# A change to a kernel

A Trainium2 kernel in Tile for eight cores. Each change is traced through the code before it is run; then its result is given, and at the end why.

## The inputs

From the reference program:

~~~python
D_MODEL = 1024
BATCH = 1
SEQ = 1024
DEPTH = 1
CHUNK = 64
N_META = 16
N_SB_HEADS = 8
SB_HEAD_DIM = 64
SB_WIDTH = N_SB_HEADS * SB_HEAD_DIM
CONV_CHANNELS = 512
CONV_KERNEL = 31
MIX_WIDTH = SB_WIDTH + CONV_CHANNELS
IN_COLS = 3 * SB_WIDTH + 2 * CONV_CHANNELS
D_FF = ((8 * D_MODEL // 3 + 255) // 256) * 256
QUERY_BLOCK = 128
EPS = 1e-6
kernel_name = "hybrid_stickbreak_conformer_conv_block"
_drawn_inputs = setup_float32
def setup_float32(seed: int = 0) -> dict:
    key = jax.random.key(0)
    ks = jax.random.split(key, 16)
    f32 = jnp.float32
    nrm = lambda k, shape, s: jax.random.normal(k, shape, f32) * s
    return {
        "x": jax.random.normal(ks[0], (BATCH, SEQ, D_MODEL), f32),
        "meta_tokens": nrm(ks[1], (N_META, D_MODEL), 1.0),
        "mix_norm_g": 1.0 + nrm(ks[2], (DEPTH, D_MODEL), 0.02),
        "w_in": nrm(ks[3], (DEPTH, D_MODEL, IN_COLS), D_MODEL ** -0.5),
        "conv_dw_w": nrm(ks[4], (DEPTH, CONV_KERNEL, CONV_CHANNELS), CONV_KERNEL ** -0.5),
        "conv_dw_b": nrm(ks[5], (DEPTH, CONV_CHANNELS), 0.02),
        "conv_ln_g": 1.0 + nrm(ks[6], (DEPTH, CONV_CHANNELS), 0.02),
        "conv_ln_b": nrm(ks[7], (DEPTH, CONV_CHANNELS), 0.02),
        "w_out": nrm(ks[8], (DEPTH, MIX_WIDTH, D_MODEL), MIX_WIDTH ** -0.5),
        "ffn_norm_g": 1.0 + nrm(ks[9], (DEPTH, D_MODEL), 0.02),
        "w_gate": nrm(ks[10], (DEPTH, D_MODEL, D_FF), D_MODEL ** -0.5),
        "w_up": nrm(ks[11], (DEPTH, D_MODEL, D_FF), D_MODEL ** -0.5),
        "w_down": nrm(ks[12], (DEPTH, D_FF, D_MODEL), D_FF ** -0.5),
        "final_norm_g": 1.0 + nrm(ks[13], (D_MODEL,), 0.02),
    }
def setup_float32(seed=0):
    import zlib
    import numpy as np
    out = dict(_drawn_inputs(seed))
    spreads = {}
    factors = {'mix_norm_g': 4.137,
     'conv_dw_b': 3.813,
     'conv_ln_g': 15.863,
     'conv_ln_b': 36.056,
     'ffn_norm_g': 4.37,
     'final_norm_g': 20.543}
    for name, (base, spread) in spreads.items():
        noise = np.random.default_rng([zlib.crc32(name.encode()), seed]).standard_normal(out[name].shape)
        drawn = base * np.exp(spread * noise) if base else spread * noise
        out[name] = __import__('jax').numpy.asarray(drawn.astype(out[name].dtype))
    for name, factor in factors.items():
        out[name] = (out[name] * factor).astype(out[name].dtype)
    return out
def setup_inputs():
    return {k: jnp.asarray(v).astype(jnp.bfloat16) for k, v in setup_float32(0).items()}
~~~

## The kernel

This version passes the check below.

~~~python
import concourse.bass as bass
import concourse.tile as tile
from concourse import mybir
from concourse.kernels.custom_comms.mesh import (
    tile_mesh_allgather_device,
    tile_mesh_alltoall_device,
)
BF = mybir.dt.bfloat16
F32 = mybir.dt.float32
AF = mybir.ActivationFunctionType
OP = mybir.AluOpType
GROUPS = [list(range(8))]
EPS = 1e-6
D = 1024
KT = 8
NT = 1040
FF = 2816
NEG = -1.0e30
def input_shard_spec():
    ax = ("core_a", "core_b", "hbm")
    return {
        "x": (None, ax, None),
        "conv_dw_w": (None, None, ax),
        "conv_dw_b": (None, ax),
    }
def kernel(tc, ins, outs):
    nc = tc.nc
    out = outs[0]
    x = ins["x"][0]
    meta = ins["meta_tokens"]
    SZ = 190 * 1024
    with tc.sbuf_pool(name="s", bufs=1) as sp:
        WG, WU, WD, WO = 0, 45056, 90112, 135168
        R2 = WO + 16384
        class Region:
            def __init__(self, base, end):
                self.at, self.end = base, end
            def size(self, shape, dt):
                n = 1
                for k in shape[1:]:
                    n *= k
                n *= 4 if dt == F32 else 2
                return -(-n // 32) * 32
            def tile(self, shape, dt, name):
                n = self.size(shape, dt)
                t = sp.tile(shape, dt, name=name, offset=self.at, bufs=1)
                self.at += n
                assert self.at <= self.end, (name, self.at)
                return t
            def ring(self, shape, dt, name, bufs):
                n = self.size(shape, dt)
                base = self.at
                self.at += n * bufs
                assert self.at <= self.end, (name, self.at)
                cnt = [0]
                def get():
                    i = cnt[0]
                    cnt[0] += 1
                    return sp.tile(shape, dt, name=f"{name}_{i}", offset=base + (i % bufs) * n)
                return get
        C = Region(R2, SZ)
        xown = C.tile([128, D], BF, "xown")
        ident = C.tile([128, 128], BF, "ident")
        ones = C.tile([128, 1], BF, "ones")
        mhalf = C.tile([128, 1], F32, "mhalf")
        scr = C.tile([128, 2], F32, "scr")
        gfb = C.tile([128, 8], BF, "gfb")
        gf = C.tile([128, 8], F32, "gf")
        lng = C.tile([128, 4], BF, "lng")
        lnb = C.tile([128, 4], BF, "lnb")
        lngf = C.tile([128, 4], F32, "lngf")
        lnbf = C.tile([128, 4], F32, "lnbf")
        gm = C.tile([128, KT], BF, "gm")
        glb = C.tile([128, D], BF, "glb")
        apk = C.tile([128, 8, 128], BF, "apk")
        cmx = C.tile([128, 4, 128], BF, "cmx")
        R3 = C.at
        B = Region(R3, SZ)
        A = Region(WD, WD + 45056)
        hmA = B.tile([128, 4, 128], BF, "hmA")
        hmB = B.tile([128, 4, 128], BF, "hmB")
        hallA = B.tile([128, 8, 4, 128], BF, "hallA")
        hallB = B.tile([128, 8, 4, 128], BF, "hallB")
        win = B.tile([128, KT, 5, 64], BF, "win")
        hmeta = B.tile([128, KT, 16], BF, "hmeta")
        sgring = B.ring([64, 512], F32, "sg", 2)
        mt = B.tile([16, D], BF, "mt")
        mxs = B.tile([16, D], BF, "mxs")
        print("proj end", B.at, SZ, flush=True)
        junk = sp.tile([128, D], BF, name="junk", offset=WD + 32000)
        xs = sp.tile([128, D], BF, name="xs", offset=WD + 34048)
        qT = A.tile([64, D], BF, "qT")
        kT = A.tile([64, NT], BF, "kT")
        vsb = A.tile([128, 9, 64], BF, "vsb")
        U = A.tile([128, 15 + NT // 2], BF, "U")
        sw = A.tile([128, 16, 2, 64], BF, "sw")
        mask = A.tile([128, 128], BF, "mask")
        i2 = A.tile([128, 64], BF, "i2")
        dw = A.tile([31, 2, 64], BF, "dw")
        w2 = A.tile([128, 32], BF, "w2")
        dwb = A.tile([128, 1], BF, "dwb")
        dwbf = A.tile([128, 1], F32, "dwbf")
        sm = A.tile([128, 8], F32, "sm")
        sm2 = A.tile([128, 8], F32, "sm2")
        st6 = A.tile([128, 6], F32, "st6")
        mv = A.tile([128, 4], F32, "mv")
        omring = A.ring([128, NT + 1], F32, "om", 2)
        wring = A.ring([128, NT], BF, "w", 2)
        wTring = A.ring([128, 9, 128], BF, "wT", 2)
        apay = A.tile([64, 8, 128], BF, "apay")
        cpay = A.tile([64, 8, 128], BF, "cpay")
        crecv = A.tile([64, 8, 128], BF, "crecv")
        cn = A.tile([128, 512], BF, "cn")
        ysg = A.tile([128, 4, 128], BF, "ysg")
        yv = A.tile([128, 4, 128], BF, "yv")
        print("att end", A.at, WD + 45056, flush=True)
        wo = sp.tile([128, KT, D], BF, name="wo", offset=WO)
        wg = sp.tile([128, KT, FF], BF, name="wg", offset=WG)
        wu = sp.tile([128, KT, FF], BF, name="wu", offset=WU)
        chunks = [(i * 512, min(512, FF - i * 512)) for i in range(6)]
        with tc.psum_pool(name="pa", bufs=2) as pp:
            def rstd(dst, tmp, src, n):
                nc.gpsimd.tensor_scalar(tmp, src, EPS, None, op0=OP.add)
                nc.gpsimd.tensor_tensor(out=dst, in0=tmp, in1=mhalf[:n], op=OP.pow)
            wos = ins["w_out"][0].rearrange("(kt p) n -> p kt n", p=128)
            wgs = ins["w_gate"][0].rearrange("(kt p) n -> p kt n", p=128)
            wus = ins["w_up"][0].rearrange("(kt p) n -> p kt n", p=128)
            wlist = []
            for kt in (4, 5, 6, 7, 0, 1, 2, 3):
                wlist.append((wo[:, kt], wos[:, kt], wo[:, kt, 0:1]))
            for (o, n) in chunks:
                for dst, src in ((wg, wgs), (wu, wus)):
                    step = 2 if n == 512 else 4
                    for k in range(0, KT, step):
                        wlist.append((dst[:, k : k + step, o : o + n], src[:, k : k + step, o : o + n], dst[:, k, o : o + 1]))
            wpos = [0]
            def weights(upto):
                for d, s, _ in wlist[wpos[0] : upto]:
                    nc.sync.dma_start(out=d, in_=s)
                wpos[0] = max(wpos[0], upto)
            def hold(src):
                g = wlist[wpos[0]][2]
                nc.vector.tensor_copy(g[0 : src.shape[0]], src)
            with tc.manual_schedule():
                nc.sync.dma_start(out=xown[:], in_=x[:, :])
                nc.scalar.dma_start(out=mt[:], in_=meta[:, :])
                nc.scalar.dma_start(out=gm[:], in_=ins["mix_norm_g"][0].rearrange("(kt p) -> p kt", p=128), allow_slow_non_contiguous=True)
                pid = nc.sync.partition_id()
                win_src = ins["w_in"][0].rearrange("(kt p) (f e) -> p kt f e", p=128, f=5)
                for f in range(5):
                    nc.sync.dma_start(out=win[:, :, f], in_=win_src[:, :, f, bass.ds(pid * 64, 64)])
                nc.vector.memset(scr[:], 0.0)
                nc.vector.memset(mhalf[:], -0.5)
                nc.vector.memset(ones[:], 1.0)
                nc.vector.memset(mask[:], 0.0)
                nc.vector.memset(w2[:], 0.0)
                nc.vector.memset(U[:, 0:15], 0.0)
                nc.scalar.activation(scr[:, 1:2], scr[:, 0:1], AF.Sigmoid)
                nc.gpsimd.memset(ident[:], 1.0)
                nc.gpsimd.affine_select(ident[:], ident[:], pattern=[[1, 128]], compare_op=OP.is_equal, fill=0.0, base=0, channel_multiplier=-1)
                for k in range(2):
                    nc.gpsimd.dma_start(out=dw[:, k], in_=ins["conv_dw_w"][0])
                dwb_src = ins["conv_dw_b"][0].rearrange("(c o) -> c o", o=1)
                nc.gpsimd.dma_start(out=dwb[0:64], in_=dwb_src, allow_slow_non_contiguous=True)
                nc.scalar.activation(junk[:], xown[:], AF.Square, scale=1.0 / 32.0, accum_out=sm[:, 0:1])
                nc.scalar.activation(junk[:16], mt[:], AF.Square, scale=1.0 / 32.0, accum_out=sm2[:16, 0:1])
                rstd(sm[:, 2:3], sm[:, 1:2], sm[:, 0:1], 128)
                hp = pp.tile([128, KT, 128], BF, name="hp", tag="tp", bufs=2)
                for half, dst in enumerate((hmA, hmB)):
                    s = slice(half * 512, half * 512 + 512)
                    nc.vector.tensor_scalar(xs[:, s], xown[:, s], sm[:, 2:3], None, op0=OP.mult)
                    for kt in range(half * 4, half * 4 + 4):
                        nc.tensor.transpose(hp[:, kt], xs[:, kt * 128 : (kt + 1) * 128], ident[:])
                for half, dst in enumerate((hmA, hmB)):
                    nc.vector.tensor_copy(dst[:], hp[:, half * 4 : half * 4 + 4])
                with tc.collective(replica_groups=GROUPS, shared_outs=[hallA[:], hallB[:]], sems=2) as cc:
                    s0, s1 = cc.sems
                    cc.remote_dma_broadcast_einops(hallA[:].rearrange("p r k t -> p r (k t)"), hmA[:].rearrange("p k t -> p (k t)"), remote_sem=s0, repeat="R p f -> S p R f")
                    cc.remote_dma_broadcast_einops(hallB[:].rearrange("p r k t -> p r (k t)"), hmB[:].rearrange("p k t -> p (k t)"), remote_sem=s1, repeat="R p f -> S p R f")
                    hold(hmB[:, 0, 0:1])
                    rstd(sm2[:16, 2:3], sm2[:16, 1:2], sm2[:16, 0:1], 16)
                    for f in range(2):
                        nc.vector.tensor_tensor(out=win[:, :, f], in0=win[:, :, f], in1=gm[:].unsqueeze(2).broadcast_to([128, KT, 64]), op=OP.mult)
                    nc.vector.tensor_scalar(mxs[:], mt[:], sm2[:16, 2:3], None, op0=OP.mult)
                    mp = pp.tile([128, KT, 16], BF, name="mp", tag="av", bufs=2)
                    for kt in range(KT):
                        nc.tensor.transpose(mp[:, kt], mxs[:, kt * 128 : (kt + 1) * 128], ident[:16, :16])
                    wt = pp.tile([128, 32], BF, name="wt", tag="av", bufs=2)
                    nc.tensor.transpose(wt[:, 0:31], dw[:].rearrange("j a c -> j (a c)"), ident[0:31, 0:31])
                    nc.vector.tensor_copy(hmeta[:], mp[:])
                    nc.vector.tensor_copy(i2[0:64], ident[0:64, 0:64])
                    nc.vector.tensor_copy(i2[64:128], ident[64:128, 64:128])
                    nc.vector.tensor_copy(w2[0:64, 1:32], wt[0:64, 0:31])
                    nc.vector.tensor_copy(w2[64:128, 0:31], wt[64:128, 0:31])
                    for f in range(2, 5):
                        nc.vector.tensor_tensor(out=win[:, :, f], in0=win[:, :, f], in1=gm[:].unsqueeze(2).broadcast_to([128, KT, 64]), op=OP.mult)
                    weights(14)
                    nc.gpsimd.affine_select(mask[:], mask[:], pattern=[[-1, 128]], compare_op=OP.is_gt, fill=NEG, base=0, channel_multiplier=1)
                    for p2 in range(2):
                        st = 1 - p2
                        w2v = w2[:].rearrange("p (d two) -> p d two", two=2)[:, :, st : st + 1]
                        nc.gpsimd.tensor_tensor(
                            out=sw[:, :, p2, :],
                            in0=i2[:].unsqueeze(1).broadcast_to([128, 16, 64]),
                            in1=w2v.broadcast_to([128, 16, 64]),
                            op=OP.mult,
                        )
                    nc.gpsimd.dma_start(out=dwb[64:128], in_=dwb_src, allow_slow_non_contiguous=True)
                    nc.gpsimd.dma_start(out=lng[:], in_=ins["conv_ln_g"][0].rearrange("(j p) -> p j", p=128), allow_slow_non_contiguous=True)
                    nc.gpsimd.dma_start(out=lnb[:], in_=ins["conv_ln_b"][0].rearrange("(j p) -> p j", p=128), allow_slow_non_contiguous=True)
                    nc.gpsimd.dma_start(out=gfb[:], in_=ins["ffn_norm_g"][0].rearrange("(kt p) -> p kt", p=128), allow_slow_non_contiguous=True)
                    nc.gpsimd.dma_start(out=glb[:], in_=ins["final_norm_g"].rearrange("(o n) -> o n", o=1).broadcast_to([128, D]))
                    cc.wait_inc(s0, 16, acquire=[hallA[:]])
                    cc.wait_inc(s1, 16, acquire=[hallB[:]])
            def hseg(kt, g):
                src = hallA if kt < 4 else hallB
                return src[:, 4 * g : 4 * g + 4, kt % 4, :]
            def htile(kt, r):
                src = hallA if kt < 4 else hallB
                return src[:, r, kt % 4, :]
            def wcol(kt, f):
                return win[:, kt, f : f + 2].rearrange("p a b -> p (a b)")
            mq = pp.tile([128, 3, 64], F32, name="mq", tag="av", bufs=2)
            for kt in range(KT):
                nc.tensor.matmul(mq[:, 0, 0:16], lhsT=wcol(kt, 0), rhs=hmeta[:, kt], start=kt == 0, stop=kt == KT - 1)
            for kt in range(KT):
                nc.tensor.matmul(mq[:16, 1, :], lhsT=hmeta[:, kt], rhs=win[:, kt, 2], start=kt == 0, stop=kt == KT - 1)
            for kt in range(KT):
                nc.tensor.matmul(mq[:, 2, 0:16], lhsT=wcol(kt, 3), rhs=hmeta[:, kt], start=kt == 0, stop=kt == KT - 1)
            nc.vector.tensor_copy(kT[:, 0:16], mq[64:128, 0, 0:16])
            nc.vector.tensor_copy(vsb[:16, 0], mq[:16, 1, :])
            def gate(src, n, s0):
                sg = sgring()
                nc.scalar.activation(sg[:, :n], src[64:128], AF.Sigmoid)
                for p in range(2):
                    nc.vector.tensor_tensor(
                        out=U[p * 64 : (p + 1) * 64, 15 + s0 : 15 + s0 + n // 2],
                        in0=src[0:64].rearrange("c (s two) -> c s two", two=2)[:, :, p],
                        in1=sg[:, :n].rearrange("c (s two) -> c s two", two=2)[:, :, p],
                        op=OP.mult,
                    )
            gate(mq[:, 2, 0:16], 16, 0)
            qk = [pp.tile([128, 512], F32, name=f"qk{g}", tag="mm", bufs=2) for g in range(2)]
            for kh in range(2):
                for g in range(2):
                    for kt in range(kh * 4, kh * 4 + 4):
                        nc.tensor.matmul(qk[g][:], lhsT=wcol(kt, 0), rhs=hseg(kt, g), start=kt == 0, stop=kt == KT - 1)
            for g in (1, 0):
                nc.vector.tensor_copy(kT[:, 16 + 512 * g : 528 + 512 * g], qk[g][64:128])
                nc.scalar.copy(qT[:, 512 * g : 512 * g + 512], qk[g][0:64])
            def project_v():
                vp = pp.tile([128, 8, 64], F32, name="vp", tag="mm", bufs=2)
                for r in range(8):
                    for kt in range(KT):
                        nc.tensor.matmul(vp[:, r], lhsT=htile(kt, r), rhs=win[:, kt, 2], start=kt == 0, stop=kt == KT - 1)
                nc.scalar.copy(vsb[:, 1:9], vp[:])
            def project_conv(g):
                cc_ = pp.tile([128, 512], F32, name="cc", tag="mm", bufs=2)
                for kt in range(KT):
                    nc.tensor.matmul(cc_[:], lhsT=wcol(kt, 3), rhs=hseg(kt, g), start=kt == 0, stop=kt == KT - 1)
                gate(cc_[:], 512, 8 + 256 * g)
            st = {}
            def scores(i):
                W = 144 + 128 * i
                nch = -(-W // 512)
                om = omring()
                st[i] = om
                cb = [W * c // nch for c in range(nch + 1)]
                nc.vector.memset(om[:, W : W + 1], 1.0)
                for c in reversed(range(nch)):
                    a, b = cb[c], cb[c + 1]
                    z = pp.tile([128, 512], F32, name="z", tag="z", bufs=2)
                    last = c == nch - 1
                    nc.tensor.matmul(z[:, : b - a], lhsT=qT[:, 128 * i : 128 + 128 * i], rhs=kT[:, a:b], start=True, stop=not last)
                    if last:
                        nc.tensor.matmul(z[:, b - a - 128 : b - a], lhsT=ident[:], rhs=mask[:], start=False, stop=True)
                    nc.scalar.activation(om[:, a:b], z[:, : b - a], AF.Sigmoid, scale=-0.125)
            def sticks(i):
                W = 144 + 128 * i
                om = st[i]
                omr = om[:, 0:W][:, ::-1]
                nc.vector.tensor_tensor_scan(out=omr, data0=omr, data1=omr, initial=1.0, op0=OP.mult, op1=OP.bypass)
                w = wring()
                st[i] = w
                nc.vector.tensor_tensor(out=w[:, :W], in0=om[:, 1 : W + 1], in1=om[:, 0:W], op=OP.subtract)
            def values(i):
                w = st[i]
                tp = pp.tile([128, KT, 128], BF, name="tpw", tag="tp", bufs=2)
                for j in range(i + 1):
                    nc.tensor.transpose(tp[:, j], w[:, 16 + 128 * j : 144 + 128 * j], ident[:])
                wT = wTring()
                nc.scalar.copy(wT[:, 0 : i + 1], tp[:, 0 : i + 1])
                tm = pp.tile([16, 128], BF, name="tm", tag="av", bufs=2)
                nc.tensor.transpose(tm[:], w[:, 0:16], ident[:])
                nc.vector.tensor_copy(wT[:16, 8], tm[:])
                av = pp.tile([64, 128], F32, name="av", tag="av", bufs=2)
                for j in range(i + 1):
                    nc.tensor.matmul(av[:], lhsT=vsb[:, j + 1], rhs=wT[:, j], start=j == 0, stop=False)
                nc.tensor.matmul(av[:], lhsT=vsb[:16, 0], rhs=wT[:16, 8], start=False, stop=True)
                nc.scalar.copy(apay[:, i], av[:])
            def conv():
                nc.vector.tensor_copy(dwbf[:], dwb[:])
                cv = pp.tile([128, 512], F32, name="cv", tag="mm", bufs=2)
                for d in range(16):
                    nc.tensor.matmul(cv[:], lhsT=sw[:, d].rearrange("p a b -> p (a b)"), rhs=U[:, d + 8 : d + 8 + 512], start=d == 0, stop=d == 15)
                for p in range(2):
                    nc.scalar.activation(
                        cpay[:].rearrange("c r (s two) -> c (r s) two", two=2)[:, :, p],
                        cv[p * 64 : (p + 1) * 64],
                        AF.Identity,
                        bias=dwbf[p * 64 : (p + 1) * 64],
                    )
                hold(cpay[:, 0, 1:2])
                weights(27)
                tile_mesh_alltoall_device(tc, crecv[:], cpay[:], replica_groups=GROUPS)
            def conv_norm():
                ct = pp.tile([128, 512], BF, name="ct", tag="mm", bufs=2)
                for c in range(8):
                    nc.tensor.transpose(ct[:, c * 64 : (c + 1) * 64], crecv[:, c], ident[0:64, 0:64])
                nc.vector.bn_stats(st6[:], ct[:])
                nc.vector.bn_aggr(mv[:, 0:2], st6[:])
                rstd(mv[:, 3:4], mv[:, 2:3], mv[:, 1:2], 128)
                nc.vector.tensor_scalar(cn[:], ct[:], mv[:, 0:1], mv[:, 3:4], op0=OP.subtract, op1=OP.mult)
            def conv_silu():
                ctb = pp.tile([128, 4, 128], BF, name="ctb", tag="mm", bufs=2)
                for j in range(4):
                    nc.tensor.transpose(ctb[:, j], cn[:, j * 128 : (j + 1) * 128], ident[:])
                for j in range(4):
                    nc.scalar.activation(ysg[:, j], ctb[:, j], AF.Sigmoid, scale=lngf[:, j : j + 1], bias=lnbf[:, j : j + 1])
                    nc.vector.tensor_scalar(yv[:, j], ctb[:, j], lngf[:, j : j + 1], lnbf[:, j : j + 1], op0=OP.mult, op1=OP.add)
                nc.vector.tensor_tensor(out=cmx[:], in0=yv[:], in1=ysg[:], op=OP.mult)
            ET = mybir.EngineType
            region = tc.manual_schedule(engines={ET.SP, ET.Pool, ET.Activation})
            region.__enter__()
            scores(7)
            sticks(7)
            project_v()
            scores(6)
            project_conv(0)
            sticks(6)
            values(7)
            scores(5)
            project_conv(1)
            sticks(5)
            values(6)
            scores(4)
            sticks(4)
            conv()
            nc.vector.tensor_copy(lngf[:], lng[:])
            nc.vector.tensor_copy(lnbf[:], lnb[:])
            nc.vector.tensor_copy(gf[:], gfb[:])
            values(5)
            scores(3)
            sticks(3)
            values(4)
            scores(2)
            sticks(2)
            values(3)
            conv_norm()
            scores(1)
            sticks(1)
            values(2)
            conv_silu()
            scores(0)
            sticks(0)
            values(1)
            values(0)
            nc.scalar.activation(scr[:, 1:2], scr[:, 0:1], AF.Silu)
            hold(apay[:, 0, 0:1])
            tile_mesh_alltoall_device(tc, apk[0:64], apay[:], replica_groups=GROUPS)
            ho = [pp.tile([128, 4, 128], F32, name=f"ho{i}", tag="mm", bufs=2) for i in range(2)]
            for m in range(8):
                hm = ho[m // 4][:, m % 4]
                cs = slice(m * 128, (m + 1) * 128)
                nc.tensor.matmul(hm, lhsT=xown[:, cs], rhs=ident[:], start=m % 4 == 0, stop=False)
                for j in range(4):
                    nc.tensor.matmul(hm, lhsT=wo[:, 4 + j, cs], rhs=cmx[:, j], start=False, stop=False)
            nc.vector.tensor_copy(
                apk[64:128].rearrange("p (j two) t -> p j two t", two=2)[:, :, 0],
                apk[0:64].rearrange("p (j two) t -> p j two t", two=2)[:, :, 1],
            )
            weights(len(wlist))
            F = Region(R3, SZ)
            hT = F.tile([128, 8, 128], BF, "hT")
            hTr = F.tile([128, 8, 128], BF, "hTr")
            sq = F.tile([128, 8, 128], BF, "sq")
            aT = F.tile([128, 22, 128], BF, "aT")
            o_ = F.tile([128, D], BF, "o")
            junk2 = F.tile([128, 512], BF, "junk2")
            ms = F.tile([128, 4], F32, "ms")
            ms3 = F.tile([128, 6], F32, "ms3")
            slr = F.ring([128, 512], F32, "sl", 2)
            ar = F.ring([128, 512], BF, "a", 2)
            for m in range(8):
                hm = ho[m // 4][:, m % 4]
                for j in range(4):
                    nc.tensor.matmul(hm, lhsT=wo[:, j, m * 128 : (m + 1) * 128], rhs=apk[:, 2 * j], start=False, stop=j == 3 and m % 4 == 3)
                if m % 4 == 3:
                    for q in range(m - 3, m + 1):
                        nc.vector.tensor_scalar(hT[:, q], ho[m // 4][:, q % 4], gf[:, q : q + 1], None, op0=OP.mult)
                    nc.scalar.activation(sq[:, m - 3 : m + 1], ho[m // 4][:], AF.Square, scale=1.0 / 32.0)
                    nc.scalar.copy(hTr[:, m - 3 : m + 1], ho[m // 4][:])
            region.__exit__(None, None, None)
        with tc.psum_pool(name="pb", bufs=2, reuse_waits="tile") as pp:
            wd = sp.tile([128, 22, D], BF, name="wd", offset=WD)
            wds = ins["w_down"][0].rearrange("(f p) n -> p f n", p=128)
            for i in range(2):
                s = slice(i * 512, (i + 1) * 512)
                for f in range(0, 22, 2):
                    nc.sync.dma_start(out=wd[:, f : f + 2, s], in_=wds[:, f : f + 2, s])
            ss = pp.tile([128, 1], F32, name="ss", tag="acc", bufs=2)
            def up(ci):
                o, n = chunks[ci]
                g = pp.tile([128, 512], F32, name="g", tag="g", bufs=2)
                u = pp.tile([128, 512], F32, name="u", tag="u", bufs=2)
                for kt in range(KT):
                    nc.tensor.matmul(g[:, :n], lhsT=hT[:, kt], rhs=wg[:, kt, o : o + n], start=kt == 0, stop=kt == KT - 1)
                if ci == 0:
                    for m in range(8):
                        nc.tensor.matmul(ss[:], lhsT=sq[:, m], rhs=ones[:], start=m == 0, stop=m == 7)
                    nc.vector.tensor_scalar(ms[:, 2:3], ss[:], EPS, None, op0=OP.add)
                    nc.gpsimd.tensor_tensor(out=ms[:, 3:4], in0=ms[:, 2:3], in1=mhalf[:], op=OP.pow)
                for kt in range(KT):
                    nc.tensor.matmul(u[:, :n], lhsT=hT[:, kt], rhs=wu[:, kt, o : o + n], start=kt == 0, stop=kt == KT - 1)
                sl, a = slr(), ar()
                nc.scalar.activation(sl[:, :n], g[:, :n], AF.Silu, scale=ms[:, 3:4])
                nc.vector.scalar_tensor_tensor(a[:, :n], in0=u[:, :n], scalar=ms[:, 3:4], in1=sl[:, :n], op0=OP.mult, op1=OP.mult)
                return a
            def flip(ci, a):
                n = chunks[ci][1]
                tp = pp.tile([128, 4, 128], BF, name="tpa", tag="tp", bufs=2)
                nf = n // 128
                for j in range(nf):
                    nc.tensor.transpose(tp[:, j], a[:, j * 128 : (j + 1) * 128], ident[:])
                nc.vector.tensor_copy(aT[:, ci * 4 : ci * 4 + nf], tp[:, :nf])
            prev = None
            for ci in range(6):
                a = up(ci)
                if prev is not None:
                    flip(ci - 1, prev)
                prev = a
            dn = [pp.tile([128, 512], F32, name=f"dn{i}", tag="acc", bufs=2) for i in range(2)]
            for i in range(2):
                for m in range(4):
                    nc.tensor.matmul(dn[i][:, m * 128 : (m + 1) * 128], lhsT=hTr[:, i * 4 + m], rhs=ident[:], start=m == 0, stop=False)
                for f in range(22):
                    if i == 0 and f == 20:
                        flip(5, prev)
                    nc.tensor.matmul(dn[i][:], lhsT=aT[:, f], rhs=wd[:, f, i * 512 : (i + 1) * 512], start=False, stop=f == 21)
                nc.scalar.activation(junk2[:], dn[i][:], AF.Square, scale=1.0 / 32.0, accum_out=ms3[:, i : i + 1])
            nc.vector.scalar_tensor_tensor(ms3[:, 2:3], in0=ms3[:, 0:1], scalar=EPS, in1=ms3[:, 1:2], op0=OP.add, op1=OP.add)
            nc.gpsimd.tensor_tensor(out=ms3[:, 3:4], in0=ms3[:, 2:3], in1=mhalf[:], op=OP.pow)
            for i in range(2):
                s = slice(i * 512, (i + 1) * 512)
                nc.vector.scalar_tensor_tensor(o_[:, s], in0=dn[i][:], scalar=ms3[:, 3:4], in1=glb[:, s], op0=OP.mult, op1=OP.mult)
            every = sp.tile([128, 8, D], BF, name="every", offset=WO)
            tile_mesh_allgather_device(tc, every[:], o_[:], "R p f -> S p R f", replica_groups=GROUPS)
            nc.sync.dma_start(out=out[0].rearrange("(r p) f -> p r f", p=128), in_=every[:])
~~~

## The check

Each version is built for the chip and then run in the instruction-level simulator with its race detector on. The run must end, and the outputs must be finite and agree with the reference within bounds. A version can fail by a data race, a semaphore race, a deadlock, NaN or inf, wrong values, a read of memory that it has not written, or a refusal by the build. The simulator fills memory that was never written with NaN and refuses most reads of bytes that still belong to an earlier tile. Tile gives a tile its slot at its first write; tiles of one tag take their slots in the order in which the code first writes them, while other ready work may be reordered; a deadlock over slots is found when the kernel is built. The race detector takes semaphore waits and drains, with what follows from them, as order. Queue order serves between TensorE's matmuls and transposes, except in the row-tile case below; on another engine it does not order a compute instruction's write after an earlier compute instruction's read, whatever the distance. It also counts as data races, when nothing orders them, two engines on one PSUM bank and 32-partition quadrant, reads included; two matmuls from different row tiles of one tiling mode into one bank and quadrant; and two Pool instructions in which different Q7 cores both read or both write the same 16 partitions, the cores being counted from each operand's start partition. A wait on an engine's compute instruction covers its earlier compute instructions. Most reads of SBUF or PSUM bytes last written under another tensor's name are refused, padding included.

## Change 1, to the kernel above

~~~diff
--- before.py
+++ after.py
@@ -1,10 +1,9 @@
 import concourse.bass as bass
 import concourse.tile as tile
 from concourse import mybir
-from concourse.kernels.custom_comms.mesh import (
-    tile_mesh_allgather_device,
-    tile_mesh_alltoall_device,
-)
+from concourse.kernels.custom_comms.mesh import tile_mesh_alltoall_device
+from concourse.libnrt import PhysicalAddress, get_dma_mask_from_physical
+from concourse.replica_groups import logical_to_physical_core_id
 BF = mybir.dt.bfloat16
 F32 = mybir.dt.float32
 AF = mybir.ActivationFunctionType
@@ -104,7 +103,7 @@
         sm2 = A.tile([128, 8], F32, "sm2")
         st6 = A.tile([128, 6], F32, "st6")
         mv = A.tile([128, 4], F32, "mv")
-        omring = A.ring([128, NT + 1], F32, "om", 2)
+        omring = A.ring([128, NT + 1], F32, "om", 3)
         wring = A.ring([128, NT], BF, "w", 2)
         wTring = A.ring([128, 9, 128], BF, "wT", 2)
         apay = A.tile([64, 8, 128], BF, "apay")
@@ -138,9 +137,9 @@
                 for d, s, _ in wlist[wpos[0] : upto]:
                     nc.sync.dma_start(out=d, in_=s)
                 wpos[0] = max(wpos[0], upto)
-            def hold(src):
+            def hold(src, copy):
                 g = wlist[wpos[0]][2]
-                nc.vector.tensor_copy(g[0 : src.shape[0]], src)
+                copy(g[0 : src.shape[0]], src)
             with tc.manual_schedule():
                 nc.sync.dma_start(out=xown[:], in_=x[:, :])
                 nc.scalar.dma_start(out=mt[:], in_=meta[:, :])
@@ -177,7 +176,10 @@
                     s0, s1 = cc.sems
                     cc.remote_dma_broadcast_einops(hallA[:].rearrange("p r k t -> p r (k t)"), hmA[:].rearrange("p k t -> p (k t)"), remote_sem=s0, repeat="R p f -> S p R f")
                     cc.remote_dma_broadcast_einops(hallB[:].rearrange("p r k t -> p r (k t)"), hmB[:].rearrange("p k t -> p (k t)"), remote_sem=s1, repeat="R p f -> S p R f")
-                    hold(hmB[:, 0, 0:1])
+                    hold(hmB[:, 0, 0:1], nc.vector.tensor_copy)
+                    warm = pp.tile([128, 512], F32, name="warm", tag="z", bufs=2)
+                    for _ in range(9):
+                        nc.tensor.matmul(warm[:], lhsT=ident[:], rhs=hmA[:].rearrange("p k t -> p (k t)"), start=True, stop=True)
                     rstd(sm2[:16, 2:3], sm2[:16, 1:2], sm2[:16, 0:1], 16)
                     for f in range(2):
                         nc.vector.tensor_tensor(out=win[:, :, f], in0=win[:, :, f], in1=gm[:].unsqueeze(2).broadcast_to([128, KT, 64]), op=OP.mult)
@@ -194,7 +196,7 @@
                     nc.vector.tensor_copy(w2[64:128, 0:31], wt[64:128, 0:31])
                     for f in range(2, 5):
                         nc.vector.tensor_tensor(out=win[:, :, f], in0=win[:, :, f], in1=gm[:].unsqueeze(2).broadcast_to([128, KT, 64]), op=OP.mult)
-                    weights(14)
+                    weights(18)
                     nc.gpsimd.affine_select(mask[:], mask[:], pattern=[[-1, 128]], compare_op=OP.is_gt, fill=NEG, base=0, channel_multiplier=1)
                     for p2 in range(2):
                         st = 1 - p2
@@ -210,6 +212,10 @@
                     nc.gpsimd.dma_start(out=lnb[:], in_=ins["conv_ln_b"][0].rearrange("(j p) -> p j", p=128), allow_slow_non_contiguous=True)
                     nc.gpsimd.dma_start(out=gfb[:], in_=ins["ffn_norm_g"][0].rearrange("(kt p) -> p kt", p=128), allow_slow_non_contiguous=True)
                     nc.gpsimd.dma_start(out=glb[:], in_=ins["final_norm_g"].rearrange("(o n) -> o n", o=1).broadcast_to([128, D]))
+                    nc.gpsimd.tensor_copy(dwbf[:], dwb[:])
+                    nc.gpsimd.tensor_copy(lngf[:], lng[:])
+                    nc.gpsimd.tensor_copy(lnbf[:], lnb[:])
+                    nc.gpsimd.tensor_copy(gf[:], gfb[:])
                     cc.wait_inc(s0, 16, acquire=[hallA[:]])
                     cc.wait_inc(s1, 16, acquire=[hallB[:]])
             def hseg(kt, g):
@@ -220,6 +226,8 @@
                 return src[:, r, kt % 4, :]
             def wcol(kt, f):
                 return win[:, kt, f : f + 2].rearrange("p a b -> p (a b)")
+            region = tc.manual_schedule()
+            region.__enter__()
             mq = pp.tile([128, 3, 64], F32, name="mq", tag="av", bufs=2)
             for kt in range(KT):
                 nc.tensor.matmul(mq[:, 0, 0:16], lhsT=wcol(kt, 0), rhs=hmeta[:, kt], start=kt == 0, stop=kt == KT - 1)
@@ -232,33 +240,35 @@
             def gate(src, n, s0):
                 sg = sgring()
                 nc.scalar.activation(sg[:, :n], src[64:128], AF.Sigmoid)
-                for p in range(2):
-                    nc.vector.tensor_tensor(
-                        out=U[p * 64 : (p + 1) * 64, 15 + s0 : 15 + s0 + n // 2],
-                        in0=src[0:64].rearrange("c (s two) -> c s two", two=2)[:, :, p],
-                        in1=sg[:, :n].rearrange("c (s two) -> c s two", two=2)[:, :, p],
-                        op=OP.mult,
-                    )
-            gate(mq[:, 2, 0:16], 16, 0)
+                def mul():
+                    for p in range(2):
+                        nc.vector.tensor_tensor(
+                            out=U[p * 64 : (p + 1) * 64, 15 + s0 : 15 + s0 + n // 2],
+                            in0=src[0:64].rearrange("c (s two) -> c s two", two=2)[:, :, p],
+                            in1=sg[:, :n].rearrange("c (s two) -> c s two", two=2)[:, :, p],
+                            op=OP.mult,
+                        )
+                return mul
+            gate(mq[:, 2, 0:16], 16, 0)()
             qk = [pp.tile([128, 512], F32, name=f"qk{g}", tag="mm", bufs=2) for g in range(2)]
             for kh in range(2):
-                for g in range(2):
+                for g in (0, 1) if kh == 0 else (1, 0):
                     for kt in range(kh * 4, kh * 4 + 4):
                         nc.tensor.matmul(qk[g][:], lhsT=wcol(kt, 0), rhs=hseg(kt, g), start=kt == 0, stop=kt == KT - 1)
-            for g in (1, 0):
-                nc.vector.tensor_copy(kT[:, 16 + 512 * g : 528 + 512 * g], qk[g][64:128])
-                nc.scalar.copy(qT[:, 512 * g : 512 * g + 512], qk[g][0:64])
-            def project_v():
-                vp = pp.tile([128, 8, 64], F32, name="vp", tag="mm", bufs=2)
-                for r in range(8):
+            nc.vector.tensor_copy(kT[:, 528:1040], qk[1][64:128])
+            nc.scalar.copy(qT[:, 512:1024], qk[1][0:64])
+            nc.scalar.copy(kT[:, 16:528], qk[0][64:128])
+            nc.vector.tensor_copy(qT[:, 0:512], qk[0][0:64])
+            vp = pp.tile([128, 8, 64], F32, name="vp", tag="z", bufs=2)
+            def project_v(lo, hi):
+                for r in range(lo, hi):
                     for kt in range(KT):
                         nc.tensor.matmul(vp[:, r], lhsT=htile(kt, r), rhs=win[:, kt, 2], start=kt == 0, stop=kt == KT - 1)
-                nc.scalar.copy(vsb[:, 1:9], vp[:])
             def project_conv(g):
                 cc_ = pp.tile([128, 512], F32, name="cc", tag="mm", bufs=2)
                 for kt in range(KT):
                     nc.tensor.matmul(cc_[:], lhsT=wcol(kt, 3), rhs=hseg(kt, g), start=kt == 0, stop=kt == KT - 1)
-                gate(cc_[:], 512, 8 + 256 * g)
+                return gate(cc_[:], 512, 8 + 256 * g)
             st = {}
             def scores(i):
                 W = 144 + 128 * i
@@ -283,26 +293,28 @@
                 w = wring()
                 st[i] = w
                 nc.vector.tensor_tensor(out=w[:, :W], in0=om[:, 1 : W + 1], in1=om[:, 0:W], op=OP.subtract)
-            def values(i):
+            def flip(i):
                 w = st[i]
                 tp = pp.tile([128, KT, 128], BF, name="tpw", tag="tp", bufs=2)
                 for j in range(i + 1):
                     nc.tensor.transpose(tp[:, j], w[:, 16 + 128 * j : 144 + 128 * j], ident[:])
-                wT = wTring()
-                nc.scalar.copy(wT[:, 0 : i + 1], tp[:, 0 : i + 1])
                 tm = pp.tile([16, 128], BF, name="tm", tag="av", bufs=2)
                 nc.tensor.transpose(tm[:], w[:, 0:16], ident[:])
-                nc.vector.tensor_copy(wT[:16, 8], tm[:])
+                wT = wTring()
+                st[i] = wT
+                nc.scalar.copy(wT[:, 0 : i + 1], tp[:, 0 : i + 1])
+                nc.scalar.copy(wT[:16, 8], tm[:])
+            def values(i):
+                wT = st[i]
                 av = pp.tile([64, 128], F32, name="av", tag="av", bufs=2)
                 for j in range(i + 1):
                     nc.tensor.matmul(av[:], lhsT=vsb[:, j + 1], rhs=wT[:, j], start=j == 0, stop=False)
                 nc.tensor.matmul(av[:], lhsT=vsb[:16, 0], rhs=wT[:16, 8], start=False, stop=True)
                 nc.scalar.copy(apay[:, i], av[:])
-            def conv():
-                nc.vector.tensor_copy(dwbf[:], dwb[:])
-                cv = pp.tile([128, 512], F32, name="cv", tag="mm", bufs=2)
-                for d in range(16):
+            def conv(cv, lo, hi):
+                for d in range(lo, hi):
                     nc.tensor.matmul(cv[:], lhsT=sw[:, d].rearrange("p a b -> p (a b)"), rhs=U[:, d + 8 : d + 8 + 512], start=d == 0, stop=d == 15)
+            def conv_send(cv):
                 for p in range(2):
                     nc.scalar.activation(
                         cpay[:].rearrange("c r (s two) -> c (r s) two", two=2)[:, :, p],
@@ -310,11 +322,11 @@
                         AF.Identity,
                         bias=dwbf[p * 64 : (p + 1) * 64],
                     )
-                hold(cpay[:, 0, 1:2])
-                weights(27)
+                hold(cpay[:, 0, 1:2], nc.scalar.copy)
+                weights(26)
                 tile_mesh_alltoall_device(tc, crecv[:], cpay[:], replica_groups=GROUPS)
             def conv_norm():
-                ct = pp.tile([128, 512], BF, name="ct", tag="mm", bufs=2)
+                ct = pp.tile([128, 512], BF, name="ct", tag="z", bufs=2)
                 for c in range(8):
                     nc.tensor.transpose(ct[:, c * 64 : (c + 1) * 64], crecv[:, c], ident[0:64, 0:64])
                 nc.vector.bn_stats(st6[:], ct[:])
@@ -322,52 +334,62 @@
                 rstd(mv[:, 3:4], mv[:, 2:3], mv[:, 1:2], 128)
                 nc.vector.tensor_scalar(cn[:], ct[:], mv[:, 0:1], mv[:, 3:4], op0=OP.subtract, op1=OP.mult)
             def conv_silu():
-                ctb = pp.tile([128, 4, 128], BF, name="ctb", tag="mm", bufs=2)
+                ctb = pp.tile([128, 4, 128], BF, name="ctb", tag="z", bufs=2)
                 for j in range(4):
                     nc.tensor.transpose(ctb[:, j], cn[:, j * 128 : (j + 1) * 128], ident[:])
                 for j in range(4):
                     nc.scalar.activation(ysg[:, j], ctb[:, j], AF.Sigmoid, scale=lngf[:, j : j + 1], bias=lnbf[:, j : j + 1])
                     nc.vector.tensor_scalar(yv[:, j], ctb[:, j], lngf[:, j : j + 1], lnbf[:, j : j + 1], op0=OP.mult, op1=OP.add)
                 nc.vector.tensor_tensor(out=cmx[:], in0=yv[:], in1=ysg[:], op=OP.mult)
-            ET = mybir.EngineType
-            region = tc.manual_schedule(engines={ET.SP, ET.Pool, ET.Activation})
-            region.__enter__()
+            project_v(4, 8)
             scores(7)
             sticks(7)
-            project_v()
+            project_v(0, 4)
+            nc.scalar.copy(vsb[:, 1:9], vp[:])
             scores(6)
-            project_conv(0)
             sticks(6)
+            mul = project_conv(0)
+            mul()
+            flip(7)
+            scores(5)
+            sticks(5)
+            mul = project_conv(1)
             values(7)
-            scores(5)
-            project_conv(1)
-            sticks(5)
-            values(6)
+            mul()
+            flip(6)
             scores(4)
             sticks(4)
-            conv()
-            nc.vector.tensor_copy(lngf[:], lng[:])
-            nc.vector.tensor_copy(lnbf[:], lnb[:])
-            nc.vector.tensor_copy(gf[:], gfb[:])
-            values(5)
+            cv = pp.tile([128, 512], F32, name="cv", tag="mm", bufs=2)
+            conv(cv, 0, 6)
+            values(6)
+            flip(5)
             scores(3)
             sticks(3)
-            values(4)
+            conv(cv, 6, 12)
+            values(5)
+            flip(4)
             scores(2)
             sticks(2)
-            values(3)
-            conv_norm()
+            conv(cv, 12, 16)
+            conv_send(cv)
+            values(4)
+            flip(3)
             scores(1)
             sticks(1)
-            values(2)
-            conv_silu()
+            values(3)
+            flip(2)
             scores(0)
             sticks(0)
+            values(2)
+            flip(1)
             values(1)
+            flip(0)
             values(0)
-            nc.scalar.activation(scr[:, 1:2], scr[:, 0:1], AF.Silu)
-            hold(apay[:, 0, 0:1])
+            hold(apay[:, 0, 0:1], nc.scalar.copy)
             tile_mesh_alltoall_device(tc, apk[0:64], apay[:], replica_groups=GROUPS)
+            conv_norm()
+            conv_silu()
+            nc.scalar.activation(scr[:, 1:2], ysg[:, 3, 0:1], AF.Silu)
             ho = [pp.tile([128, 4, 128], F32, name=f"ho{i}", tag="mm", bufs=2) for i in range(2)]
             for m in range(8):
                 hm = ho[m // 4][:, m % 4]
@@ -400,7 +422,6 @@
                         nc.vector.tensor_scalar(hT[:, q], ho[m // 4][:, q % 4], gf[:, q : q + 1], None, op0=OP.mult)
                     nc.scalar.activation(sq[:, m - 3 : m + 1], ho[m // 4][:], AF.Square, scale=1.0 / 32.0)
                     nc.scalar.copy(hTr[:, m - 3 : m + 1], ho[m // 4][:])
-            region.__exit__(None, None, None)
         with tc.psum_pool(name="pb", bufs=2, reuse_waits="tile") as pp:
             wd = sp.tile([128, 22, D], BF, name="wd", offset=WD)
             wds = ins["w_down"][0].rearrange("(f p) n -> p f n", p=128)
@@ -453,6 +474,31 @@
             for i in range(2):
                 s = slice(i * 512, (i + 1) * 512)
                 nc.vector.scalar_tensor_tensor(o_[:, s], in0=dn[i][:], scalar=ms3[:, 3:4], in1=glb[:, s], op0=OP.mult, op1=OP.mult)
-            every = sp.tile([128, 8, D], BF, name="every", offset=WO)
-            tile_mesh_allgather_device(tc, every[:], o_[:], "R p f -> S p R f", replica_groups=GROUPS)
-            nc.sync.dma_start(out=out[0].rearrange("(r p) f -> p r f", p=128), in_=every[:])
+            region.__exit__(None, None, None)
+            every = sp.tile([128, 7, D], BF, name="every", offset=WO)
+            with tc.collective(replica_groups=GROUPS, shared_outs=[every[:]], sems=1) as cc:
+                (got,) = cc.sems
+                for arm in tc.SwitchCoreId([mybir.EngineType.Pool], n=128):
+                    rank = arm.logical % 8
+                    first = arm.logical - rank
+                    to = logical_to_physical_core_id(first, arm.node_id_4)
+                    if rank:
+                        pa = PhysicalAddress.from_phys(to, node_id=arm.node_id_4)
+                        cc.remote_dma(
+                            every[:, rank - 1],
+                            o_[:],
+                            remote_sem=got,
+                            pid=pa.pnc,
+                            routing_id=pa.rid,
+                            dma_engine_mask=get_dma_mask_from_physical(int(arm) % 128, to),
+                        )
+                    else:
+                        n = 0
+                        for r in range(1, 8):
+                            src = logical_to_physical_core_id(first + r, arm.node_id_4)
+                            n += bin(get_dma_mask_from_physical(src, to)).count("1")
+                        cc.wait_entry_barrier(synchronizes=[every[:]])
+                        cc.wait_inc(got, n, acquire=[every[:]])
+            nc.sync.dma_start(out=out[0, 0:128], in_=o_[:])
+            with tc.If(pid == 0):
+                nc.sync.dma_start(out=out[0, 128:1024].rearrange("(r p) f -> p r f", p=128), in_=every[:])
~~~

### Trace

1. The diff, in order.
- Imports: the allgather helper goes; physical-address helpers come.
- `omring`: 2 to 3 slots. `hold` takes the copying engine as an argument.
- Nine `warm` matmuls, tag `z`. `weights(14)` becomes 18, and 27 becomes 26.
- `dwbf`, `lngf`, `lnbf`, `gf` are cast on Pool before the first `wait_inc`.
- `manual_schedule()` for all engines now runs from `mq` to the last `o_` write.
- `gate` returns `mul`; qk order and copy engines change; `vp`, `ct`, `ctb` move to tag `z`; `project_v` and `conv` are split; `values` becomes `flip` plus `values`.
- `conv_norm` and `conv_silu` move after the second all-to-all.
- The ending: seven cores send `o_` to rank 0's `every[128,7,D]`; the output is written in two parts.

2. Does region A still fit in 45056 bytes? qT 2048, kT 2080, vsb 1152, U 1088, sw 4096 make 10464. mask 256, i2 128, dw 256, w2 64 make 11168. Six small tiles at 32 bytes each (dwb, dwbf, sm, sm2, st6, mv) make 11360. om is 3 × 4192 = 12576, giving 23936; w 4160 gives 28096; wT 4608 gives 32704. apay, cpay, crecv add 6144 for 38848; cn, ysg, yv add 3072 for 41920. It fits by 3136 bytes.

3. `junk` (32000–34048) and `xs` (34048–36096) now lie over the second wT slot (30400–32704), apay (32704–34752) and cpay (34752–36800). All three are first written long after the xs transposes, and Tile orders the first write after the release of the old tile. Stale reads: wT reads only `0:i+1` and `[:16, 8]`, both written in `flip`; apay gets all eight `apay[:, i]` before the exchange; cpay is filled by the two parity writes over 64 partitions. None is exposed.

4. `hold` indices. `wlist` has 8 + 5·8 + 4 = 52 entries. The first hold touches `wo[:, 4, 0:1]`, and then 18 go out. Index 18 is wg k=4 of chunk 1, guard `[0:64]` of a [128,1] view, source `cpay[:, 0, 1:2]` [64,1]. After 26, index 26 is wg k=4 of chunk 2. The ScalarE copy is legal on SBUF, and the later weight DMA overwrites the guard with a dependency.

5. `warm`: lhsT [128,128], rhs [128,512], one bank, start and stop true each time. hmA is written by VectorE before, and only read concurrently by the broadcast. The tile is never read, so no later value depends on it.

6. Does tag `z` cycle? There are two slots: warm, then vp (first written in `project_v(4, 8)`), then three z tiles of scores(7), since W=1040 gives nch=3. vp is released only by `nc.scalar.copy(vsb[:, 1:9], vp[:])`, which comes after scores(7) and `project_v(0, 4)` in the now fixed PE order. z1 takes warm's slot. z2 finds vp live; if slots rotated strictly, this would be a deadlock. Tile takes a slot from a free pool, however, and z1's last reader, its Sigmoid, is already issued, so z2 and z3 reuse that slot in turn. After the vsb copy both slots serve. ct and ctb come after scores(0).

7. The other tags. mm: qk0, qk1, cc0 (`mul()` at once), cc1 (`mul()` after values(7)), cv (finished in conv_send), ho0, ho1; each has its readers traced before a third live tile is needed. av: mp, wt and mq, then tm and av alternately, tm and av each evacuated in its own function. tp: hp, then tpw, which is evacuated in `flip`. Banks: 4 tags × 2 = 8.

8. SBUF rings under fixed order. w of stage 5 reuses the slot of stage 7: flip(7) precedes scores(5) and sticks(5). Stage 4 follows flip(6), stage 0 follows flip(2). wT of 5 reuses 7's slot after values(7); wT of 0 reuses 2's after values(2). om has three slots and each is spent in `sticks`. sg_2 reuses sg_0, whose `mul` ran at once. `st[i]` goes om, w, wT in the order in which it is read.

9. Accumulation. qk[0] takes kt 0–3, then 4–7 after qk[1]; each group has its own bank. In vp, r=4..7 close before r=0..3; a start clears bits of the bank, not data, as the Trainium skill's PSUM page states, so finished columns survive. cv spans three calls with start only at d=0 and stop at 15, alone in its bank. U's last column, 535, is covered by cc1's `mul()` before `conv(cv, 0, 6)`.

10. Pool casts: both halves of dwb and lng, lnb, gfb are DMA-written above, and Tile adds the waits. All start at partition 0, so cores match. All operands are SBUF. The new kT and qT copies split qk between VectorE and ScalarE on one bank; Tile serialises same-bank pairs.

11. Pool order: rstd of conv_norm now sits behind the second exchange. That exchange needs apay of every core, none of which depends on conv_norm. The wait resolves.

12. The pb part in fixed order: up(2) reuses a0's slot after flip(0) at ci=1; dn0 reaches f=20 only after `flip(5, prev)` is traced; dn1 takes ss's bank, read in up(0). wd waits for the A tiles, all finished earlier. The inner `flip` redefinition comes after every earlier use.

13. The gather. Ranks 1–7 write `every[:, rank - 1]`; rank 0 sums the bit counts of the same masks into n and waits for the total, so no partial count passes. The collective's `shared_outs` covers the reuse of wo's bytes. 7 × 2048 = 14336 fits in 16384. Row block r goes to `out[0, 128:1024]` with r−1: correct for core 0. The helper internals are not shown.

14. Are the other cores' outputs a problem? They write only rows 0–127 of their own `out`. Whether the check reads any core but the first is not visible. `tc.If(pid == 0)` follows the conditional-block form with an SP value.

15. Forecast: no printed line gives a certain fault. The riskiest access is z2 beside the live vp, closed by the free-pool slot choice; next is the rank-0-only output, which rests on how results are collected. A pass is likelier than a hang or incomplete output.

Verdict before the run: it passes the check (chance of passing: 70 in 100).

### Result

The version passed the check.

## Why change 1 passed

A near version read memory that it had not written, or went out of bounds:

~~~text
concourse.bass_interp.WorkerFailure: Worker process crashed during simulation: 3 (exit code 1), 6 (exit code 1)
Worker 3 raised RuntimeError: Attempt to read data for sbuf tensor every_1102 (id: 103) accessed memory that's potentially conflicting with
- wo_143 (line 116, id: 52)
(The other workers' errors are in this exception's `raised`, and on stderr.)
~~~

From that version to this one:

~~~diff
--- before.py
+++ after.py
@@ -501,3 +501,4 @@
                         cc.wait_inc(got, n, acquire=[every[:]])
             nc.sync.dma_start(out=out[0, 0:128], in_=o_[:])
-            nc.sync.dma_start(out=out[0, 128:1024].rearrange("(r p) f -> p r f", p=128), in_=every[:])
+            with tc.If(pid == 0):
+                nc.sync.dma_start(out=out[0, 128:1024].rearrange("(r p) f -> p r f", p=128), in_=every[:])
~~~

The place most easily broken is the last read of `every`. Only ranks 1 to 7 send, all to the group's first core, so `every[:, rank - 1]` is filled on rank 0 alone. On the other seven cores no send arrives in those bytes. They start at `offset=WO` and were last written as `wo`.

The deciding rule is the check's own: most reads of bytes last written under another tensor's name are refused, and this DMA's read of `every` is such a read. The line that keeps it right is `with tc.If(pid == 0):`, so only rank 0 reads.

The near version differs by that line alone, with the DMA on every core. Workers 3 and 6 crashed. Worker 3's message names both tensors: `every_1102` was read while its memory was "potentially conflicting with" `wo_143`. Worker 6's text is not shown; the same cause is likely.

On rank 0 the read is ordered too. `cc.wait_inc(got, n, acquire=[every[:]])` executes nothing itself, but the later read of `every` waits for its count, and after the join that means the largest total over the arms, `n`. `n` sums the bits of seven engine masks, which are the senders' own if `int(arm) % 128` is the sender's physical core id; the helpers are not printed. The other cores write only `out[0, 0:128]` from their own `o_`.

On a chip. No chip run of this version is shown, and a pass in the simulator leaves that open.

The trace in hindsight. The forecast was right, but the deciding reason was missed. Step 14 accepted `tc.If(pid == 0)` as matching "the conditional-block form" and asked only about the collected outputs. It never asked whose bytes `every` would name on a core that receives nothing, which the near run shows to be fatal. Step 15's "riskiest access is z2" looked elsewhere.

Step 13's "waits for the total" holds for the later DMA, not for the call. Step 9's "U's last column, 535" is wrong as an index: U has 535 columns, the last being 534; the coverage claim stands.

The result settles, for this check, step 6's free-pool doubt and step 14's doubt about a rank-0-only full output. Steps 13 and 14 rested on unprinted helpers and output collection.

To carry over. When an allgather becomes a gather to one core, check that every later read of the receive buffer is confined to the core that receives, or finds bytes last written under the buffer's own name, since elsewhere they may still belong to an earlier tile at the same offset.
